# A change to a kernel

A Trainium2 kernel in Tile. Each change is traced through the code before it is run; then its result is given, and at the end why.

## The inputs

From the reference program:

~~~python
D_MODEL = 1024
BATCH = 1
SEQ = 512
DEPTH = 2
CTX_LEN = 256
GRID_W = 64
N_EVEN = (DEPTH + 1) // 2
N_ODD = DEPTH // 2
EPS = 1e-6
HY_WIDTH = D_MODEL // 2
HY_SHORT_K = 3
HY_EMB_DIM = 33
HY_FILTER_HIDDEN = 64
HY_DECAY_FAST = 0.3
HY_DECAY_SLOW = 1.5
HY_DECAY_TARGET = 1e-2
NA_HEADS = 8
NA_HEAD_DIM = 64
NA_WIDTH = NA_HEADS * NA_HEAD_DIM
NA_WIN_ROWS = 8
NA_WIN_COLS = 16
NA_QBLOCK_COLS = 16
NA_KBLOCK_COLS = 32
CONF_WIDTH = D_MODEL
CONF_K = 31
D_FF = 2816
FFN_CONV_K = 3
NEG_BIG = -1e30
kernel_name = 'hybrid_hyena_natten_conformer_dit'
~~~

The reference program's inputs, by name, type and shape:

~~~text
x: float32 [1, 512, 1024]
c: float32 [1, 1024]
ctx: float32 [1, 256, 1024]
c_ctx: float32 [1024]
w_mod: float32 [2, 1024, 6144]
b_mod: float32 [2, 6144]
g_mix_pre: float32 [2, 1024]
g_mix_post: float32 [2, 1024]
g_ffn_pre: float32 [2, 1024]
g_ffn_post: float32 [2, 1024]
w_in: float32 [1, 1024, 3072]
w_out: float32 [1, 1024, 1024]
hy_short_w: float32 [1, 3, 1536]
hy_short_b: float32 [1, 1536]
hy_f_w1: float32 [1, 33, 64]
hy_f_b1: float32 [1, 64]
hy_f_w2: float32 [1, 64, 64]
hy_f_b2: float32 [1, 64]
hy_f_w3: float32 [1, 64, 64]
hy_f_b3: float32 [1, 64]
hy_f_w4: float32 [1, 64, 1024]
hy_f_freq: float32 [1, 3, 64]
hy_bias: float32 [1, 512]
na_rpb: float32 [1, 8, 15, 31]
cf_w_pw1: float32 [1, 1024, 2048]
cf_b_pw1: float32 [1, 2048]
cf_w_dw: float32 [1, 31, 1024]
cf_b_dw: float32 [1, 1024]
cf_ln_g: float32 [1, 1024]
cf_ln_b: float32 [1, 1024]
cf_w_pw2: float32 [1, 1024, 1024]
cf_b_pw2: float32 [1, 1024]
ffn_w_up: float32 [2, 1024, 5632]
ffn_w_dw: float32 [2, 3, 5632]
ffn_b_dw: float32 [2, 5632]
ffn_w_down: float32 [2, 2816, 1024]
~~~

## The kernel

This version passes the check below. Parts that the changes do not touch are left out, as marked.

~~~python
import math
from contextlib import ExitStack
import numpy as np
import concourse.bass as bass
import concourse.tile as tile
from concourse import mybir
from concourse._compat import with_exitstack
F32 = mybir.dt.float32
F32R = mybir.dt.float32r
AF = mybir.ActivationFunctionType
ALU = mybir.AluOpType
AX = mybir.AxisListType
P = 128
T = 512
# ... lines 15 to 18 left out
TWO_PI = 2.0 * math.pi
MAGIC = 12582912.0
PI_F = 3.1415925
def shape_constants():
# ... lines 23 to 27 left out
    S = np.sin(th * (np.pi / 2048))
# ... lines 29 to 35 left out
    ti = np.zeros((2, P, 2, 2, 256))
    for fc in range(2):
# ... lines 38 to 40 left out
    ti = ti.reshape(2, P, 1024)
# ... lines 42 to 49 left out
    cst = np.concatenate([rot, sel], 1)
# ... lines 51 to 57 left out
    zT = np.ascontiguousarray(z.T)
# ... lines 59 to 61 left out
    dec = np.exp(-t01.astype(f64)[:, None] * deltas[None, :])
    rows = np.concatenate([2 * (128 * hf + np.arange(128)) + par for par in range(2) for hf in range(2)])
    dec = dec[rows].reshape(4, P, 512).transpose(1, 0, 2).reshape(P, 2048)
# ... lines 65 to 68 left out
    for i, j in enumerate((0, 1, 3)):
        for s in range(2):
            for c in range(8):
                qc = 16 * j + 8 * s + c
                ws = min(max(qc - 8, 0), 48)
# ... lines 74 to 87 left out
        on = ((loc >= keep[0]) & (loc < keep[1]))[:, None]
# ... lines 89 to 94 left out
        on = ((np.arange(128) >= keep[0]) & (np.arange(128) < keep[1]))[None, :]
# ... lines 96 to 108 left out
def layout(inp):
    a = {}
    pk, cols = [], {}
# ... lines 112 to 118 left out
        for i, nm in enumerate(("sh1", "sc1", "ga1", "sh2", "sc2", "ga2")):
# ... lines 120 to 131 left out
    flt = np.stack([g["hy_f_b1"][0], g["hy_f_b2"][0], g["hy_f_b3"][0],
# ... lines 133 to 174 left out
class Stream:
    def __init__(self, load, split):
        self.load, self.split = load, split
        self.items, self.raws, self.got = [], [], []
        self.n_load = self.n_split = self.n_get = 0
    def add(self, srcs, alloc=None):
        self.items += [(s, alloc) for s in srcs]
    def loads(self, upto):
        while self.n_load < min(upto, len(self.items)):
            self.raws.append(self.load(self.items[self.n_load][0]))
            self.n_load += 1
    def splits(self, upto):
        while self.n_split < min(upto, len(self.items)):
            self.loads(self.n_split + 1)
            self.got.append(self.split(self.raws[self.n_split], self.items[self.n_split][1]))
# ... lines 190 to 194 left out
    def get(self, n_split=2, n_load=3):
        self.splits(self.n_get + 1)
        r = self.got[self.n_get]
        self.got[self.n_get] = None
        self.n_get += 1
        self.ahead(n_split, n_load)
        return r
@with_exitstack
def backbone_kernel(ctx: ExitStack, tc: tile.TileContext, a, cols, out, dump=None, stop=None, mark=lambda s: None):
    nc = tc.nc
    V, A, G, PE, SP = nc.vector, nc.scalar, nc.gpsimd, nc.tensor, nc.sync
    PSUM = bass.MemoryType.PSUM
    n_ = [0]
    def nm(s):
        n_[0] += 1
        return f"{s}_{n_[0]}"
    cpool = ctx.enter_context(tc.tile_pool(name="consts", bufs=1))
    tiny = ctx.enter_context(tc.tile_pool(name="tiny", bufs=24))
    colp = ctx.enter_context(tc.tile_pool(name="colp", bufs=16))
    wpool = ctx.enter_context(tc.tile_pool(name="w", bufs=8))
    rpool = ctx.enter_context(tc.tile_pool(name="raw", bufs=3))
    spool = ctx.enter_context(tc.tile_pool(name="s", bufs=31))
    pspool = ctx.enter_context(tc.tile_pool(name="ps", bufs=8, space=PSUM))
    ext = [None]
    def s4(dt=F32, shape=(P, 2, 512), n="s"):
        return spool.tile(list(shape), dt, name=nm(n), tag="s")
    def w4(dt=F32, shape=(P, 2, 512), n="w"):
        return wpool.tile(list(shape), dt, name=nm(n), tag="w")
    def x4(dt=F32, shape=(P, 2, 512), n="x"):
        return ext[0].tile(list(shape), dt, name=nm(n), tag="x")
    def ps(n="ps"):
# ... lines 226 to 231 stand in the diff
        return ap.bitcast(F32)
    def mm3(o, ah, al, bh, bl, start, stop):
        PE.matmul(o, ah, bh, start=start, stop=False)
        PE.matmul(o, ah, bl, start=False, stop=False)
        PE.matmul(o, al, bh, start=False, stop=stop)
    def dmp(name, ap):
        if dump is not None:
            dump(name, ap)
    def load(src):
        r = rpool.tile([P, 1024], F32, name=nm("raw"), tag="raw")
        SP.dma_start(r, src)
        return r
    def split(r, alloc):
        mk = alloc or (lambda: w4(F32R, (P, 1024)))
        hi, lo = mk(), mk()
        A.copy(hi, r)
        V.tensor_tensor(lo, r, f(hi), op=ALU.subtract)
        return hi, lo
    ws = Stream(load, split)
# ... lines 251 to 261 left out
        order += [4 + i, 8 + i, i]
    ws.add([a["win"][n] for n in order])
    ws.add([a["win"][16 + p] for p in range(4)])
    ws.add([flat(a["wv"][p], "p a b -> p (a b)") for p in range(4)])
    ws.add([a["win"][12 + p] for p in range(4)])
    ws.add([a["wout"][k] for k in range(8 - KEEP)])
    ws.add([a["wout"][k] for k in range(8 - KEEP, 8)], wkeep)
    def add_ffn(l):
        ws.add([flat(a["wup"][l, i, g], "p k n -> p (k n)") for i in range(NFF) for g in range(2)])
        ws.add([a["wdn"][l, k] for k in range(NFF - KEEP)])
        ws.add([a["wdn"][l, k] for k in range(NFF - KEEP, NFF)], wkeep)
    add_ffn(0)
    for hf in range(2):
        ws.add([flat(a["pw1"][hf, k], "p a b -> p (a b)") for k in range(4)])
        ws.add([flat(a["pw1"][hf, k], "p a b -> p (a b)") for k in range(4, 8)], wext)
    ws.add([a["pw2"][k] for k in range(4)])
    ws.add([a["pw2"][k] for k in range(4, 8)], wext)
    add_ffn(1)
    pk = cpool.tile([P, a["pk"].shape[1]], F32, name="pk")
    SP.dma_start(pk, a["pk"])
    def pc(name, i=None):
        o, w = cols[name]
# ... lines 284 to 296 stand in the diff
    G.dma_start(zt[64:128, 512:1024], a["qrow"].partition_broadcast(64))
    xc = []
    for c in range(4):
        t_ = s4(F32, (P, 1024), "xc")
        SP.dma_start(t_, a["x"][c * P:(c + 1) * P])
        xc.append(t_)
    ident = cpool.tile([P, P], F32, name="ident")
    G.memset(ident, 0.0)
    G.affine_select(out=ident, in_=ident, pattern=[[-1, P]], compare_op=ALU.not_equal, fill=1.0,
                    base=0, channel_multiplier=1)
    ones = cpool.tile([P, P], F32, name="ones")
    G.memset(ones, 1.0)
    nhalf = cpool.tile([P, 1], F32, name="nhalf")
    G.memset(nhalf, -0.5)
    SCT = s4(F32, (P, 8, 32), "SCT")
    G.memset(SCT, 0.0)
    sc = cpool.tile([P, 8], F32, name="sc")
    A.activation(sc, pc("c"), AF.Silu, bias=0.0, scale=1.0)
    A.copy(SCT[:, :, 0], sc)
    A.activation(SCT[:, :, 1], pc("cctx"), AF.Silu, bias=0.0, scale=1.0)
    def rstd(sums):
        v = t1()
        if len(sums) == 2:
            G.tensor_scalar(v, sums[0], sums[1], EPS, op0=ALU.add, op1=ALU.add)
        else:
            G.tensor_scalar(v, sums[0], EPS, None, op0=ALU.add)
        r = t1()
        G.tensor_tensor(r, v, nhalf, op=ALU.pow)
        return r
    def sumsq(src, junk):
        s = t1()
        A.activation(junk, src, AF.Square, scale=1.0 / 32.0, accum_out=s)
        return s
    MOD = {}
# ... lines 331 to 346 stand in the diff
                V.scalar_tensor_tensor(acc, rs[k], sc[:, 0:1], init, op0=ALU.mult, op1=ALU.add)
            else:
                V.scalar_tensor_tensor(acc, rs[k], sc[:, k:k + 1], acc, op0=ALU.mult, op1=ALU.add)
            yield acc
    def mod_cols(l, which):
        p0 = 0 if which == 1 else 3
        gname = f"gmp{l}" if which == 1 else f"gfp{l}"
        res = []
        for q, kind in ((p0, "sh"), (p0 + 1, "sc")):
# ... lines 356 to 361 stand in the diff
            yield
            c = col8()
            V.tensor_tensor(c, pm[:, 0:8], pc(f"b{kind}{which}{l}"), op=ALU.add)
            if kind == "sc":
                c2 = col8()
                V.scalar_tensor_tensor(c2, c, 1.0, pc(gname), op0=ALU.add, op1=ALU.mult)
                c = c2
            res.append(c)
        MOD[(l, which)] = (res[1], res[0])
        yield
    def mod_gate(l, which):
        p0 = 2 if which == 1 else 5
        binit = s4(F32, (P, 1024), "binit")
        G.memset(binit, 0.0)
        SP.dma_start(binit[0:1, :], a["bmod"][l, p0])
        gp = s4(F32, (P, 1024), "gp")
        SP.dma_start(gp, a["gpost"][l, which - 1].partition_broadcast(P))
# ... lines 379 to 384 stand in the diff
            PE.matmul(pm, ones, acc[:, h * 512:(h + 1) * 512], start=True, stop=True)
            V.tensor_tensor(gg[:, h * 512:(h + 1) * 512], pm, gp[:, h * 512:(h + 1) * 512], op=ALU.mult)
        MOD[(l, which, "g")] = gg
        yield
    bg = []
    def bg_step(n=1):
        for _ in range(n):
            while bg:
                try:
                    next(bg[0])
                    break
                except StopIteration:
                    bg.pop(0)
    def bg_drain():
        while bg:
            bg_step()
    def norm_chunk(hc):
        junk = s4(F32, (P, 1024), "junk")
        r = rstd([sumsq(hc, junk)])
        V.tensor_scalar(junk, hc, r, None, op0=ALU.mult)
        return junk
    def alloc_hT():
        return [s4(F32R, n="hTh") for _ in range(4)], [s4(F32R, n="hTl") for _ in range(4)]
    def hk(hT, kc, lo, sl=slice(None)):
        return hT[lo][kc // 2][:, kc % 2, sl]
    def to_T(xns, half, hT, evac):
        sl = slice(half * 256, half * 256 + 256)
        for kp in range(4):
            pt = ps("pt")
            for q in range(2):
                for c in range(2):
                    kc = 2 * kp + q
                    PE.transpose(pt[:, q * 256 + c * P:q * 256 + (c + 1) * P],
                                 xns[c][:, kc * P:(kc + 1) * P], ident)
            X = s4(F32, (P, 2, 256), "X")
            for q in range(2):
                evac(X[:, q], 2 * kp + q, pt[:, q * 256:(q + 1) * 256])
            o_h = hT[0][kp][:, :, sl]
            V.tensor_copy(o_h, X)
            V.tensor_tensor(hT[1][kp][:, :, sl], X, f(o_h), op=ALU.subtract)
    def affine(Ac, Bc):
        def ev(o, kc, p_):
            A.activation(o, p_, AF.Identity, bias=Bc[:, kc:kc + 1], scale=Ac[:, kc:kc + 1])
# ... lines 428 to 430 left out
        sums = [sumsq(y2[i], junk[:, i * 512:(i + 1) * 512]) for i in range(2)]
# ... lines 432 to 435 left out
        V.tensor_tensor(hc, hc, junk, op=ALU.add)
    def gemm_td(nk, keep, act, after, nxt, late=None, nbg=1):
# ... lines 438 to 452 left out
        for k in range(nk - keep):
            wu = ws.get()
# ... lines 455 to 457 left out
            early.append((k, *ac, *wu))
            bg_step(nbg)
# ... lines 460 to 465 left out
        for k in range(nk - keep, nk):
            wu = ws.get(2)
            kept.append((k, *actp(k), *wu))
        ws.ahead(nxt)
        for t in range(4):
            for k, ah, al, wh, wl in kept:
                one(k, t, ah, al, wh, wl)
            after(t, acc[t])
    def stage_end(l, which, nl=None, nwhich=None, last=False, pre=None):
        st_ = {}
        def after(t, acc):
            if t == 0 and not last:
                st_["hT"] = alloc_hT()
            if t == 2 and not last:
                to_T([st_[0], st_[1]], 0, st_["hT"], affine(*MOD[(nl, nwhich)]))
            if pre is not None:
                pre(acc)
            post_chunk(acc, h[t], MOD[(l, which, "g")])
            if last:
                SP.dma_start(out[0, t * P:(t + 1) * P], h[t])
                return
            st_[t] = norm_chunk(h[t])
        def late():
            to_T([st_[2], st_[3]], 1, st_["hT"], affine(*MOD[(nl, nwhich)]))
        return after, late, st_
    mix = ctx.enter_context(ExitStack())
    att = mix.enter_context(tc.tile_pool(name="att", bufs=4))
    def p8(dt=F32R, shape=(P, 4, 512), n="p8"):
        return att.tile(list(shape), dt, name=nm(n), tag="p8")
    def strip(ap):
        return ap.rearrange("p (s r c) -> p r s c", s=8, r=8, c=8)
    def nat(ap):
        return ap.rearrange("p (r s c) -> p r s c", s=8, r=8, c=8)
    mark("prologue")
    tfr = [w4(F32, (P, 1024), "tfr") for _ in range(2)]
    for i in range(2):
        SP.dma_start(tfr[i], a["tf"][:, i * 1024:(i + 1) * 1024])
    land = []
    dec = []
    for k in range(8):
        for p in range(2):
            j = 2 * k + p
            if j < 6:
                r = s4(F32, (P, 1024), "land")
            elif j % 2:
                r = rpool.tile([P, 1024], F32, name=nm("land"), tag="raw")
            else:
                r = w4(F32, (P, 1024), "land")
            SP.dma_start(r, a["wmod"][0, p, k])
            land.append(r)
        if k == 2:
            for i in range(2):
# ... lines 518 to 534 stand in the diff
    gps = [None] * 4
    def gemv_k(k):
        for p in range(2):
            g = k % 4
            for h_ in range(2):
                if gps[p * 2 + h_] is None:
                    gps[p * 2 + h_] = ps("g")
# ... lines 542 to 555 stand in the diff
        pt = ps("pt")
        for c in range(4):
            PE.transpose(pt[:, c * P:(c + 1) * P], xns[c][:, kc * P:(kc + 1) * P], ident)
        A.copy(strip(xT[kc // 2][:, kc % 2]), nat(pt))
# ... lines 560 to 574 stand in the diff
    gemv_k(1)
    TFh = [w4(F32R, n="TFh") for _ in range(2)]
    TFl = [w4(F32R, n="TFl") for _ in range(2)]
    for i in range(2):
        hv = flat(TFh[i], "p a b -> p (a b)")
        A.copy(hv, tfr[i])
        V.tensor_tensor(flat(TFl[i], "p a b -> p (a b)"), tfr[i], f(hv), op=ALU.subtract)
    def tfs(lo, ch, cs, fc):
        t_ = (TFl if lo else TFh)[ch // 2]
        return t_[:, ch % 2, cs * 256 + fc * P:cs * 256 + (fc + 1) * P]
    fa = [p8(n="fah"), p8(n="fal")]
    fb = [p8(n="fbh"), p8(n="fbl")]
# ... lines 587 to 593 stand in the diff
            V.tensor_tensor(X, pm, dec[ch // 2][:, ch % 2], op=ALU.mult)
            A.copy(dst[0][:, ch], X)
            V.tensor_tensor(dst[1][:, ch], X, f(dst[0][:, ch]), op=ALU.subtract)
        for lo in range(2):
            t_ = s4(F32R, n="neg")
            A.mul(t_, f(dst[lo][:, 2:4]), -1.0)
            neg[(key, lo)] = t_
    filt("a", fa, 0)
    gemv_k(2)
    gemv_k(3)
    filt("b", fb, 1)
    gemv_k(4)
    gemv_k(5)
    K = {}
    tm_ = {}
    def kspec(fc, pr):
        kt = s4(n="K")
        K[(fc, pr)] = kt
        quad = []
        for key, src, cs in (("a", fa, pr), ("b", fb, 1 - pr)):
            pm = ps("pk")
            for ch in range(4):
                if pr and ch >= 2:
                    mh, ml = (neg[(key, lo)][:, ch - 2] for lo in range(2))
                else:
                    mh, ml = src[0][:, ch], src[1][:, ch]
                mm3(pm, tfs(0, ch, cs, fc), tfs(1, ch, cs, fc), mh, ml, ch == 0, ch == 3)
            quad.append(pm)
        i = pr * 2 + fc
        ca, sa = cst[:, i:i + 1], cst[:, 4 + i:5 + i]
        tm = s4(n="ktmp")
        A.mul(tm[:, 0], quad[1], sa)
# ... lines 626 to 645 stand in the diff
        s = col8()
        V.tensor_tensor(s, pv[:, 1, :, i], pc("bsc10"), op=ALU.add)
        aa = col8()
        V.scalar_tensor_tensor(aa, s, 1.0, pc("gmp0"), op0=ALU.add, op1=ALU.mult)
        MOD[key] = (aa, b)
    ws.loads(2)
    hT = alloc_hT()
    Ac, Bc = MOD[(0, 1)]
    for kc in range(8):
        src = xT[kc // 2][:, kc % 2]
        G.tensor_scalar(src, src, Ac[:, kc:kc + 1], Bc[:, kc:kc + 1], op0=ALU.mult, op1=ALU.add)
        A.copy(hk(hT, kc, 0), src)
# ... lines 658 to 665 stand in the diff
        return
    cT = [[s4(F32R, (P, 4, 256), "cT") for _ in range(2)] for _ in range(2)]
    cns = []
    def ctx_load():
        for c in range(2):
            t_ = s4(F32, (P, 1024), "cx")
            SP.dma_start(t_, a["ctx"][c * P:(c + 1) * P])
            cns.append(t_)
    def ctx_norm():
        for c in range(2):
            cns[c] = norm_chunk(cns[c])
    def ctx_T():
        ev = affine(*MOD["ctx"])
        for kp in range(4):
            pt = ps("pt")
            for q in range(2):
                for c in range(2):
                    kc = 2 * kp + q
                    PE.transpose(pt[:, q * 256 + c * P:q * 256 + (c + 1) * P], cns[c][:, kc * P:(kc + 1) * P], ident)
            X = s4(F32, (P, 2, 256), "X")
            for q in range(2):
                ev(X[:, q], 2 * kp + q, pt[:, q * 256:(q + 1) * 256])
            oh = cT[0][kp // 2][:, (kp % 2) * 2:(kp % 2) * 2 + 2]
            V.tensor_copy(oh, X)
            V.tensor_tensor(cT[1][kp // 2][:, (kp % 2) * 2:(kp % 2) * 2 + 2], X, f(oh), op=ALU.subtract)
    def ck(kc, lo, sl=slice(None)):
        return cT[lo][kc // 4][:, kc % 4, sl]
    mark("uproj")
    bg += [mod_gate(0, 1)]
    def wst(u, kc):
        return u[0][:, kc * P:(kc + 1) * P], u[1][:, kc * P:(kc + 1) * P]
    x0 = [s4(n="x0") for _ in range(2)]
    pp = [s4(n="p") for _ in range(2)]
    def conv3(pz, dst, wk, bk, w, i):
        A.activation(dst, pz, AF.Identity, bias=pc(bk, i), scale=pc(wk + "1", i))
        V.scalar_tensor_tensor(dst[:, 1:w], pz[:, 0:w - 1], pc(wk + "0", i), dst[:, 1:w], op0=ALU.mult, op1=ALU.add)
        V.scalar_tensor_tensor(dst[:, 0:w - 1], pz[:, 1:w], pc(wk + "2", i), dst[:, 0:w - 1], op0=ALU.mult, op1=ALU.add)
    pT = []
    def p_T(i):
        if not pT:
            pT.extend([p8(n="pTh"), p8(n="pTl")])
        pi = pp[i // 2][:, i % 2]
        pt = ps("pt")
        for ch in range(4):
            s0 = 256 * (ch % 2) + ch // 2
            PE.transpose(pt[:, ch * P:(ch + 1) * P], pi[:, s0:s0 + 255:2], ident)
        pv = pt.rearrange("p (a b) -> p a b", a=4)
# ... lines 713 to 715 left out
    def u_mm(pz, u, kc):
        wh, wl = wst(u, kc)
        mm3(nat(pz), wh, wl, strip(hk(hT, kc, 0)), strip(hk(hT, kc, 1)), kc == 0, kc == 7)
    def u_ev(n, pz):
        dst = x0[n // 2][:, n % 2] if n < 4 else s4(n="uc")[:, 0]
# ... lines 721 to 723 left out
    for i in range(4):
# ... lines 725 to 727 left out
            pzs = [ps("pz"), ps("pz")]
# ... lines 729 to 732 left out
        for n in (4 + i, 8 + i, i)[2 if i == 0 else 0:]:
            u = ws.get(1, 2)
            pz = ps("pz")
# ... lines 736 to 746 left out
    bg_drain()
# ... lines 748 to 750 left out
    def k_proj(pr):
        u = ws.get(1, 2)
        pz, px = ps("pz"), ps("px")
        for kc in range(8):
            wh, wl = wst(u, kc)
            mm3(pz, wh, wl, hk(hT, kc, 0), hk(hT, kc, 1), kc == 0, kc == 7)
            mm3(px[:, 0:256], wh, wl, ck(kc, 0), ck(kc, 1), kc == 0, kc == 7)
        def ev():
            t_ = s4(F32R, n="kT")
# ... lines 760 to 766 left out
    def fdft(fc):
        q4 = {}
        for par in (1, 0):
            for cs in range(2):
                pm = ps("pv")
                for hf in range(2):
                    ch = par * 2 + hf
                    mm3(pm, tfs(0, ch, cs, fc), tfs(1, ch, cs, fc), pT[0][:, ch], pT[1][:, ch], hf == 0, hf == 1)
                q4[(cs, par)] = pm
        def prod():
            od = s4(n="od")
            A.copy(od[:, 0], q4[(0, 1)])
            A.copy(od[:, 1], q4[(1, 1)])
# ... lines 780 to 786 left out
            for pr, v in ((0, v0), (1, v1)):
                kt = K[(fc, pr)]
                yy = s4(n="yy")
                tm = od if pr else s4(n="ytm")
                G.tensor_tensor(tm, v, kt[:, 1:2].broadcast_to([P, 2, 512]), op=ALU.mult)
                V.tensor_tensor(yy, v, kt[:, 0:1].broadcast_to([P, 2, 512]), op=ALU.mult)
                y.append((yy, tm))
# ... lines 794 to 797 left out
            (y0, _), (y1, _) = y
            for j, (op, s) in enumerate(((ALU.add, 0), (ALU.add, 1), (ALU.subtract, 0), (ALU.subtract, 1))):
                X = (v0 if j < 2 else v1)[:, j % 2]
                V.tensor_tensor(X, y0[:, s], y1[:, 1 - s], op=op)
                A.copy(eh[:, j], X)
                V.tensor_tensor(el[:, j], X, f(eh[:, j]), op=ALU.subtract)
            E[fc] = (eh, el)
        return prod
    ev = k_proj(0)
    p_T(3)
    ev()
    ev = k_proj(1)
    pr0 = fdft(0)
    ev()
    pr0()
    mark("fdft")
# ... lines 814 to 825 stand in the diff
            kc = 2 * kp + q
            ns = slice(q * 512, (q + 1) * 512)
            for c in range(6):
                if c < 4:
                    sl = slice(c * P, (c + 1) * P)
                    ah, al = hk(hT, kc, 0, sl), hk(hT, kc, 1, sl)
                else:
# ... lines 833 to 844 stand in the diff
        A.copy(t_[:, 0], vacc[c])
        V.tensor_tensor(t_[:, 1], vacc[c], f(t_[:, 0]), op=ALU.subtract)
        Vt[2 * c if c < 4 else ("c", c - 4)] = t_
    for s in (1, 3, 5):
        t_ = s4(F32R, n="Vsh")
# ... lines 850 to 867 stand in the diff
        py = ps("py")
        ms = slice(m * P, (m + 1) * P)
        for par in range(2):
            o = py[:, par * 256:(par + 1) * 256]
            for fc in range(2):
                for cs in range(2):
                    ns = slice(cs * 512 + par * 256, cs * 512 + par * 256 + 256)
                    eh, el = E[fc]
                    j = par * 2 + cs
                    mm3(o, eh[:, j, ms], el[:, j, ms], TI[fc][0][:, ns], TI[fc][1][:, ns],
                        fc == 0 and cs == 0, fc == 1 and cs == 1)
        pi = pp[m // 2][:, m % 2]
# ... lines 880 to 893 stand in the diff
    for b in BM:
        G.memset(b, 0.0)
    qz = [[s4(F32R, n="qz") for _ in range(2)] for _ in range(2)]
# ... lines 897 to 903 stand in the diff
        if hd < 8:
            rps[hd] = w4(F32, (P, 1024), "rp")
            SP.dma_start(rps[hd][:, 0:768], a["rpb"][hd])
    def bm_make(hd):
# ... lines 908 to 913 stand in the diff
            q2 = qz[pr % 2]
            A.copy(q2[0][rs, e], qf[pr // 2][rs, pr % 2])
            V.tensor_tensor(q2[1][rs, e], qf[pr // 2][rs, pr % 2], f(q2[0][rs, e]), op=ALU.subtract)
    blk = {}
    def a_scores(i):
        hd, j = i // 4, i % 4
        pr, e = hd // 2, hd % 2
        pscore = ps("sc")
        qs = slice(j * P, (j + 1) * P)
        ks = slice(64 * KS[j], 64 * KS[j] + 256)
        qh, ql = qz[pr % 2][0][:, e, qs], qz[pr % 2][1][:, e, qs]
        kh, kl = kT[pr][:, 0, ks], kT[pr][:, 1, ks]
        mm3(pscore[:, 0:256], qh, ql, kh, kl, True, True)
        mm3(pscore[:, 256:512], qh, ql, kc_h[:, pr], kc_l[:, pr], True, True)
        if i % 2 == 0:
            blk["P"] = s4(n="P")
        blk[i] = dict(ps=pscore, P=blk["P"][:, i % 2], sm=t1())
    def a_exp(i):
        b = blk[i]
        hd, j = i // 4, i % 4
        mn = t1()
        V.tensor_tensor_reduce(b["P"], b["ps"], BM[(0, 1, 1, 2)[j]][:, hd % 2], scale=-1.0, scalar=3.0e38,
                               op0=ALU.add, op1=ALU.min, accum_out=mn)
        A.activation(b["P"], b["P"], AF.Exp, bias=mn, scale=-1.0, accum_out=b["sm"])
    def a_norm(i):
        b = blk[i]
        rc = t1()
        V.reciprocal(rc, b["sm"])
        G.tensor_scalar(b["P"], b["P"], rc, 1.0, op0=ALU.mult, op1=ALU.mult)
    PT = {}
    def a_T(i):
        b = blk[i]
        b["pt"] = ps("pt")
        for c in range(4):
            PE.transpose(b["pt"][:, c * P:(c + 1) * P], b["P"][:, c * P:(c + 1) * P], ident)
    def a_split(i):
        hd, j = i // 4, i % 4
        if j == 0:
            PT[hd] = (p8(n="PTh"), p8(n="PTl"))
        qs = slice(j * P, (j + 1) * P)
# ... lines 954 to 1008 stand in the diff
    ext[0] = ctx.enter_context(tc.tile_pool(name="ext", bufs=8))
    h = []
    for c in range(4):
        t_ = s4(F32, (P, 1024), "h")
        SP.dma_start(t_, a["x"][c * P:(c + 1) * P])
        h.append(t_)
    def act_mix(k):
        if k < 4:
            t_ = s4(F32R, n="yH")
            src = yh[k // 2][:, k % 2]
            A.copy(t_[:, 0], src)
            V.tensor_tensor(t_[:, 1], src, f(t_[:, 0]), op=ALU.subtract)
        else:
            t_ = yA[k - 4]
        return t_[:, 0], t_[:, 1]
    after, late, st_ = stage_end(0, 1, 0, 2)
    gemm_td(8, KEEP, act_mix, after, 4)
    hT = st_["hT"]
    dmp("h1", h[0])
    if stop == "mix":
        return
    def ffn(l, hT, late, after, nxt, nbg):
        mark(f"ffn{l}")
        gu = []
        def conv_out(i, gi, pz, cv):
            conv3(pz, cv[:, gi], f"fw{l}", f"fb{l}", T, gi * NFF + i)
            if gi == 0:
                A.activation(cv[:, 0], cv[:, 0], AF.Silu, bias=0.0, scale=1.0)
                return
            if i % 2 == 0:
                gu.append(s4(n="gu"))
            V.tensor_tensor(gu[i // 2][:, i % 2], cv[:, 0], cv[:, 1], op=ALU.mult)
        us = [ws.get(3 - j, 3) for j in range(4)]
        pzs = [ps("pz") for _ in range(4)]
        for half in range(2):
            sl = slice(half * 256, half * 256 + 256)
            for j in range(4):
                if j == 0 and half:
                    late()
                for kc in range(8):
                    wh, wl = wst(us[j], kc)
                    mm3(pzs[j][:, sl], wh, wl, hk(hT, kc, 0, sl), hk(hT, kc, 1, sl), kc == 0, kc == 7)
                if half:
                    ws.ahead(1 + j // 2)
# ... lines 1053 to 1055 left out
        for i in range(2, NFF):
            cv = s4(n="cv")
            for gi in range(2):
                u = ws.get(2)
                pz = ps("pz")
                for kc in range(8):
                    wh, wl = wst(u, kc)
# ... lines 1063 to 1067 left out
        def act(k):
            t_ = s4(F32R, n="gs")
            src = gu[k // 2][:, k % 2]
# ... lines 1071 to 1073 left out
        bg_drain()
        gemm_td(NFF, KEEP, act, after, nxt)
    bg += [mod_gate(0, 2), mod_cols(1, 1), mod_gate(1, 1)]
    after, late2, st2 = stage_end(0, 2, 1, 1)
    ffn(0, hT, late, after, 4, 2)
    hT, late = st2["hT"], late2
# ... lines 1080 to 1118 left out
    def taps(cs, hf):
        pm = ps("pm")
# ... lines 1121 to 1156 left out
        V.tensor_tensor(yl_, y, f(yh_), op=ALU.subtract)
        return yh_, yl_
    parts = {0: [(0, 0)], 1: [(0, 1), (1, 2)], 2: [(1, 1), (2, 2)], 3: [(2, 3)]}
    def c_inv(hf, t, Yb):
        hs = slice(hf * 512, (hf + 1) * 512)
        po = ps("po")
# ... lines 1163 to 1197 left out
    for t in range(4):
# ... lines 1199 to 1201 left out
        if t < 3:
            Y1.append(c_prod(1, *fw))
    lT = alloc_hT()
    bg_drain()
    def ln(t):
# ... lines 1207 to 1210 left out
        G.tensor_scalar(r, mv[:, 1:2], EPS, None, op0=ALU.add)
        G.tensor_tensor(r, r, nhalf, op=ALU.pow)
        V.tensor_scalar(yc[t], yc[t], mv[:, 0:1], r, op0=ALU.subtract, op1=ALU.mult)
    def silu_ev(o, kc, p_):
        A.activation(o, p_, AF.Silu, bias=pc("lnb", kc), scale=pc("lng", kc))
    mark("ln+pw2")
    for t in range(4):
        ln(t)
    dmp("cd", yc[0])
    to_T([yc[0], yc[1]], 0, lT, silu_ev)
    b2 = s4(F32, (P, 1024), "b2")
    SP.dma_start(b2, a["bpw2"].rearrange("a b -> (a b)").partition_broadcast(P))
# ... lines 1223 to 1225 left out
    after, late2, st2 = stage_end(1, 1, 1, 2, pre=add_b2)
    gemm_td(8, 4, lambda k: (hk(lT, k, 0), hk(lT, k, 1)), after, 4,
            late=lambda: to_T([yc[2], yc[3]], 1, lT, silu_ev))
    hT = st2["hT"]
    dmp("h3", h[0])
    if stop == "conf":
        return
    bg += [mod_gate(1, 2)]
    after, _, _ = stage_end(1, 2, last=True)
    ffn(1, hT, late2, after, 0, 2)
def build(nc, arrays, cols, dbg=None, stop=None, mark=lambda s: None):
    a = {}
    for name, arr in arrays.items():
        a[name] = nc.dram_tensor(f"in_{name}", arr.shape, F32, kind="ExternalInput").ap()
    out = nc.dram_tensor("out", (1, T, D), F32, kind="ExternalOutput").ap()
    dump = None
    if dbg is not None:
        def dump(name, ap):
            shp = tuple(ap.shape)
# ... lines 1245 to 1251 stand in the diff
    from concourse.bass_utils import run_bass_kernel_spmd as _run
    arrays, cols = layout(inputs)
    nc = _bacc.Bacc("TRN2", target_bir_lowering=False, num_devices=1)
    build(nc, arrays, cols)
    r = _run(nc, [{f"in_{k}": v for k, v in arrays.items()}], core_ids=[0])
    return r.results[0]["out"]
~~~

## The check

Each version is built for the chip and then run in the instruction-level simulator with its race detector on. The run must end, and the outputs must be finite and agree with the reference within bounds. A version can fail by a data race, a semaphore race, a deadlock, NaN or inf, wrong values, a read of memory that it has not written, or a refusal by the build. The simulator fills memory that was never written with NaN and refuses most reads of bytes that still belong to an earlier tile. Tile gives a tile its slot at its first write; tiles of one tag take their slots in the order in which the code first writes them, while other ready work may be reordered; a deadlock over slots is found when the kernel is built. The race detector takes semaphore waits and drains, with what follows from them, as order. Queue order serves between TensorE's matmuls and transposes, except in the row-tile case below; on another engine it does not order a compute instruction's write after an earlier compute instruction's read, whatever the distance. It also counts as data races, when nothing orders them, two engines on one PSUM bank and 32-partition quadrant, reads included; two matmuls from different row tiles of one tiling mode into one bank and quadrant; and two Pool instructions in which different Q7 cores both read or both write the same 16 partitions, the cores being counted from each operand's start partition. A wait on an engine's compute instruction covers its earlier compute instructions. Most reads of SBUF or PSUM bytes last written under another tensor's name are refused, padding included.

## Change 1, to the kernel above

~~~diff
--- before.py
+++ after.py
@@ -226,6 +226,8 @@
         return pspool.tile([P, 512], F32, name=nm(n), tag="ps")
     def t1(w=1, n="t"):
         return tiny.tile([P, w], F32, name=nm(n), tag="tiny")
+    def col8x(n, w):
+        return cpool.tile([P, w], F32, name=nm(n))
     def col8(n="col"):
         return colp.tile([P, 8], F32, name=nm(n), tag="col")
     def f(ap):
@@ -284,13 +286,14 @@
         return pk[:, o:o + w] if i is None else pk[:, o + i:o + i + 1]
     cst = cpool.tile([P, 10], F32, name="cst")
     SP.dma_start(cst, a["cst"])
-    fl = cpool.tile([64, 256], F32, name="fl")
+    fl = cpool.tile([P, 192], F32, name="fl")
     G.dma_start(fl[:33, 0:64], a["fw1"])
     zt = s4(F32, (P, 1024), "zt")
     G.dma_start(zt[:33, 0:512], a["zT"])
-    G.dma_start(fl[:, 64:128], a["fw2"])
-    G.dma_start(fl[:, 128:192], a["fw3"])
-    G.dma_start(fl[:, 192:256], a["fw3"])
+    for i in range(2):
+        rs = slice(64 * i, 64 * i + 64)
+        G.dma_start(fl[rs, 64:128], a["fw2"])
+        G.dma_start(fl[rs, 128:192], a["fw3"])
     w4x = s4(F32, (P, 1024), "w4x")
     G.dma_start(w4x[0:64, 0:512], a["fw4"][:, 0:512])
     G.dma_start(w4x[64:128, 0:512], a["fw4"][:, 512:1024])
@@ -331,16 +334,13 @@
     def gemv_acc(l, p, init=None):
         rs = []
         def ld(k):
-            r = s4(F32, (P, 1024), "gr")
-            SP.dma_start(r, a["wmod"][l, p, k])
-            rs.append(r)
+            rs.append(load(a["wmod"][l, p, k]))
         acc = s4(F32, (P, 1024), "acc")
         ld(0)
-        ld(1)
         yield None
         for k in range(8):
-            if k < 6:
-                ld(k + 2)
+            if k < 7:
+                ld(k + 1)
             if k == 0 and init is None:
                 V.tensor_scalar(acc, rs[k], sc[:, 0:1], None, op0=ALU.mult)
             elif k == 0:
@@ -356,6 +356,9 @@
             acc = None
             for acc in gemv_acc(l, q):
                 yield
+            yield
+            yield
+            yield
             pm = ps("pm")
             for m in range(8):
                 PE.matmul(pm[:, m:m + 1], acc[:, m * P:(m + 1) * P], ones[:, 0:1], start=True, stop=True)
@@ -379,6 +382,9 @@
         acc = None
         for acc in gemv_acc(l, p0, init=binit):
             yield
+        yield
+        yield
+        yield
         gg = s4(F32, (P, 1024), "gg")
         for h in range(2):
             pm = ps("pm")
@@ -518,17 +524,13 @@
                 d_ = s4(n="dec")
                 SP.dma_start(d_, a["dec"][:, i * 1024:(i + 1) * 1024])
                 dec.append(d_)
-    def sin_stage(src, i, dst, w, np_):
+    def sin_stage(src, i, dst, w):
         x_ = s4(F32, (P, 1024), "sx")
-        v, k = x_[:np_, 0:w], x_[:np_, 512:512 + w]
-        V.tensor_scalar(v, src, pc("flt", i)[:np_], pc("flt", 3 + i)[:np_], op0=ALU.add, op1=ALU.mult)
+        v, k = x_[:, 0:w], x_[:, 512:512 + w]
+        V.tensor_scalar(v, src, pc("flt", i), pc("flt", 3 + i), op0=ALU.add, op1=ALU.mult)
         V.tensor_scalar(k, v, 1.0 / TWO_PI, MAGIC, op0=ALU.mult, op1=ALU.add)
         V.tensor_scalar(k, k, MAGIC, None, op0=ALU.subtract)
-        c1 = 6.28125
-        c2 = np.float32(TWO_PI - c1)
-        c2 = float(np.frombuffer((np.frombuffer(c2.tobytes(), np.uint32) & 0xFFFFF000).tobytes(), np.float32)[0])
-        c3 = TWO_PI - c1 - c2
-        for cc in (c1, c2, c3):
+        for cc in (6.28125, TWO_PI - 6.28125):
             V.scalar_tensor_tensor(v, k, -cc, v, op0=ALU.mult, op1=ALU.add)
         V.tensor_scalar(v, v, PI_F, -PI_F, op0=ALU.min, op1=ALU.max)
         A.activation(dst, v, AF.Sin, bias=0.0, scale=1.0)
@@ -542,14 +544,17 @@
                 PE.matmul(gps[p * 2 + h_][32 * g:32 * g + 32], SCT[:, k], land[2 * k + p][:, h_ * 512:(h_ + 1) * 512],
                           start=k < 4, stop=k >= 4)
     hdn = s4(F32, (P, 1024), "hdn")
-    h1, h2 = hdn[:64, 0:512], hdn[:64, 512:1024]
+    h1, h2 = hdn[:, 0:256], hdn[:, 256:512]
     pm = ps("pf")
-    PE.matmul(pm[:64], fl[:33, 0:64], zt[:33, 0:512], start=True, stop=True)
-    sin_stage(pm[:64], 0, h1, 512, 64)
+    for i in range(2):
+        PE.matmul(pm[64 * i:64 * i + 64, 0:256], fl[:33, 0:64], zt[:33, 256 * i:256 * i + 256], start=True, stop=True)
+    sin_stage(pm[:, 0:256], 0, h1, 256)
     xns = [norm_chunk(xc[c]) for c in range(2)]
     pm = ps("pf")
-    PE.matmul(pm[:64], fl[:, 64:128], h1, start=True, stop=True)
-    sin_stage(pm[:64], 1, h2, 512, 64)
+    for i in range(2):
+        rs = slice(64 * i, 64 * i + 64)
+        PE.matmul(pm[rs, 0:256], fl[rs, 64:128], h1[rs], start=True, stop=True)
+    sin_stage(pm[:, 0:256], 1, h2, 256)
     xns += [norm_chunk(xc[c]) for c in range(2, 4)]
     xT = [s4(n="xT") for _ in range(4)]
     def x_T(kc):
@@ -560,15 +565,19 @@
     for kc in range(4):
         x_T(kc)
     pm = ps("pf")
-    PE.matmul(pm, fl[:, 128:256], h2, start=True, stop=True)
-    V.tensor_scalar(w4x[0:64, 512:1024], w4x[0:64, 0:512], -1.0, None, op0=ALU.mult)
-    V.tensor_tensor(w4x[64:128, 0:512], w4x[64:128, 0:512], zt[64:128, 512:1024], op=ALU.mult)
-    V.tensor_copy(w4x[64:128, 512:1024], w4x[64:128, 0:512])
+    for o, i, src in ((slice(0, 256), 0, slice(0, 256)), (slice(256, 512), 1, slice(0, 256))):
+        rs = slice(64 * i, 64 * i + 64)
+        PE.matmul(pm[0:64, o], fl[rs, 128:192], h2[rs, src], start=True, stop=True)
+    for o, i, src in ((slice(0, 255), 0, slice(1, 256)), (slice(255, 511), 1, slice(0, 256)),
+                      (slice(511, 512), 1, slice(255, 256))):
+        rs = slice(64 * i, 64 * i + 64)
+        PE.matmul(pm[64:128, o], fl[rs, 128:192], h2[rs, src], start=True, stop=True)
+    G.tensor_scalar(w4x[0:64, 512:1024], w4x[0:64, 0:512], -1.0, None, op0=ALU.mult)
+    G.tensor_tensor(w4x[64:128, 0:512], w4x[64:128, 0:512], zt[64:128, 512:1024], op=ALU.mult)
+    G.tensor_copy(w4x[64:128, 512:1024], w4x[64:128, 0:512])
     h3 = s4(F32, (P, 1024), "h3")
-    sin_stage(pm, 2, h3[:, 0:512], 512, P)
-    G.dma_start(h3[64:128, 512:1023], h3[64:128, 1:512])
-    G.memset(h3[64:128, 1023:1024], 0.0)
-    A.copy(h3[0:64, 512:1024], h3[0:64, 0:512])
+    sin_stage(pm, 2, h3[:, 0:512], 512)
+    G.memset(h3[64:128, 511:512], 0.0)
     for kc in range(4, 8):
         x_T(kc)
     gemv_k(0)
@@ -587,7 +596,7 @@
     neg = {}
     def filt(key, dst, which):
         for ch in range(4):
-            s0 = 512 + 256 * (ch % 2) + ch // 2
+            s0 = 256 * (ch % 2) + ch // 2
             pm = ps("pf")
             PE.matmul(pm, h3[:, s0:s0 + 255:2], w4x[:, which * 512:(which + 1) * 512], start=True, stop=True)
             X = s4(F32, (P, 1024), "fx")[:, 0:512]
@@ -626,20 +635,21 @@
         A.mul(tm[:, 1], quad[1], ca)
         V.scalar_tensor_tensor(kt[:, 0], quad[0], ca, tm[:, 0], op0=ALU.mult, op1=ALU.subtract)
         V.scalar_tensor_tensor(kt[:, 1], quad[0], sa, tm[:, 1], op0=ALU.mult, op1=ALU.add)
-    kspec(0, 0)
     gemv_k(6)
-    kspec(0, 1)
     gemv_k(7)
     R = [s4(F32, (P, 1024), "R") for _ in range(2)]
     for i in range(4):
         eng = A.copy if i % 2 else V.tensor_copy
         eng(R[i // 2][:, (i % 2) * 512:(i % 2 + 1) * 512], gps[i])
-    pm = ps("pm")
+    RS = col8x("RS", 32)
     for p in range(2):
-        for m in range(8):
-            PE.matmul(pm[:, (p * 8 + m) * 2:(p * 8 + m) * 2 + 2], R[p][:, m * P:(m + 1) * P], cst[:, 8:10],
-                      start=True, stop=True)
-    pv = pm[:, 0:32].rearrange("p (a m i) -> p a m i", a=2, m=8)
+        for mh in range(2):
+            pm = ps("pm")
+            for m in range(4):
+                PE.transpose(pm[:, m * P:(m + 1) * P], R[p][:, (mh * 4 + m) * P:(mh * 4 + m + 1) * P], ident)
+            V.tensor_reduce(RS[:, p * 16 + mh * 8:p * 16 + mh * 8 + 8].rearrange("p (m i) -> p m i", i=2),
+                            pm.rearrange("p (m g j) -> p m j g", m=4, g=4)[:, :, 0:2, :], axis=AX.X, op=ALU.add)
+    pv = RS.rearrange("p (a m i) -> p a m i", a=2, m=8)
     for i, key in enumerate(((0, 1), "ctx")):
         b = col8()
         V.tensor_tensor(b, pv[:, 0, :, i], pc("bsh10"), op=ALU.add)
@@ -658,8 +668,9 @@
         V.tensor_tensor(hk(hT, kc, 1), src, f(hk(hT, kc, 0)), op=ALU.subtract)
         if kc == 1:
             ws.splits(2)
-    kspec(1, 0)
-    kspec(1, 1)
+    for fc in range(2):
+        for pr in range(2):
+            kspec(fc, pr)
     dmp("hT_hi", hT[0][0])
     dmp("K00", K[(0, 0)])
     if stop == "prologue":
@@ -814,12 +825,14 @@
     ev = k_proj(2)
     pr1 = fdft(1)
     ev()
+    bg_step(2)
     pr1()
     ev = k_proj(3)
     ev()
     bg_step(2)
     mark("vproj")
     vacc = [ps("va") for _ in range(6)]
+    TI = {}
     for kp in range(4):
         wh, wl = ws.get(2, 2)
         for q in range(2):
@@ -833,12 +846,9 @@
                     sl = slice((c - 4) * P, (c - 3) * P)
                     ah, al = ck(kc, 0, sl), ck(kc, 1, sl)
                 mm3(vacc[c], ah, al, wh[:, ns], wl[:, ns], kc == 0, kc == 7)
-        bg_step(2)
-    TI = {}
-    for fc in range(2):
-        r = rpool.tile([P, 1024], F32, name=nm("tir"), tag="raw")
-        SP.dma_start(r, a["ti"][fc])
-        TI[fc] = split(r, None)
+        if kp in (1, 2):
+            TI[kp - 1] = split(load(a["ti"][kp - 1]), None)
+        bg_step(1)
     Vt = {}
     for c in range(6):
         t_ = s4(F32R, n="V")
@@ -850,18 +860,6 @@
         G.dma_start(t_[0:64], Vt[s - 1][64:128])
         G.dma_start(t_[64:128], Vt[s + 1][0:64])
         Vt[s] = t_
-    mark("qproj")
-    qf = [s4(n="q") for _ in range(2)]
-    def q_proj(pr):
-        u = ws.get(1, 2)
-        pz = ps("pz")
-        for kc in range(8):
-            wh, wl = wst(u, kc)
-            mm3(pz, wh, wl, hk(hT, kc, 0), hk(hT, kc, 1), kc == 0, kc == 7)
-        A.mul(qf[pr // 2][:, pr % 2], pz, 0.125)
-    for pr in range(2):
-        q_proj(pr)
-        bg_step(3)
     mark("inv")
     yh = [s4(n="yh") for _ in range(2)]
     for m in range(4):
@@ -880,14 +878,17 @@
         V.scalar_tensor_tensor(pi.rearrange("p (i e) -> p i e", e=2), pi.rearrange("p (i e) -> p i e", e=2),
                                pc("hyb", m), py.rearrange("p (e i) -> p i e", e=2), op0=ALU.mult, op1=ALU.add)
         V.tensor_tensor(yh[m // 2][:, m % 2], pi, x0[m // 2][:, m % 2], op=ALU.mult)
-    dmp("p", pT[0])
-    dmp("x0", x0[0])
-    dmp("yh", yh[0])
-    for pr in range(2, 4):
-        q_proj(pr)
-        bg_step(3)
-    bg_drain()
-    mark("att")
+    mark("qproj")
+    qf = [s4(n="q") for _ in range(2)]
+    def q_proj(pr):
+        u = ws.get(1, 2)
+        pz = ps("pz")
+        for kc in range(8):
+            wh, wl = wst(u, kc)
+            mm3(pz, wh, wl, hk(hT, kc, 0), hk(hT, kc, 1), kc == 0, kc == 7)
+        A.mul(qf[pr // 2][:, pr % 2], pz, 0.125)
+    q_proj(0)
+    bg_step(1)
     mask = w4(F32, (P, 1024), "mask")
     SP.dma_start(mask[:, 0:768], a["mask"])
     BM = [w4(n="BM") for _ in range(3)]
@@ -897,7 +898,6 @@
     for q2 in qz:
         for q_ in q2:
             G.memset(f(q_), 0.0)
-    yA = [None] * 4
     KS = (0, 1, 3, 4)
     rps = {}
     def rp_load(hd):
@@ -908,6 +908,18 @@
         for i in range(3):
             G.tensor_tensor(BM[i][:, hd % 2, 0:256], rps[hd][:, i * 256:(i + 1) * 256], mask[:, i * 256:(i + 1) * 256],
                             op=ALU.add)
+    rp_load(0)
+    rp_load(1)
+    bm_make(0)
+    for pr in range(1, 4):
+        q_proj(pr)
+        bg_step(1)
+    bm_make(1)
+    dmp("p", pT[0])
+    dmp("x0", x0[0])
+    dmp("yh", yh[0])
+    mark("att")
+    yA = [None] * 4
     def qz_make(pr):
         for e in range(2):
             rs = slice(64 * e, 64 * e + 64)
@@ -954,55 +966,58 @@
         pv = blk.pop(i)["pt"].rearrange("p (a b) -> p a b", a=4)
         A.copy(PT[hd][0][:, :, qs], pv)
         V.tensor_tensor(PT[hd][1][:, :, qs], pv, f(PT[hd][0][:, :, qs]), op=ALU.subtract)
-    def a_pv(hd):
+    PO = {}
+    def a_pv(i):
+        hd, j = i // 4, i % 4
+        pr = hd // 2
+        PTh, PTl = PT[hd]
+        if j == 0:
+            PO[hd] = ps("po")
+        po = PO[hd]
+        cs_ = slice(pr * P, (pr + 1) * P)
+        qs = slice(j * P, (j + 1) * P)
+        for c in range(2):
+            vt = Vt[KS[j] + 2 * c]
+            mm3(po[:, qs], vt[:, 0, cs_], vt[:, 1, cs_], PTh[:, c, qs], PTl[:, c, qs], c == 0, False)
+        if j == 3:
+            for c in range(2):
+                vt = Vt[("c", c)]
+                mm3(po, vt[:, 0, cs_], vt[:, 1, cs_], PTh[:, 2 + c], PTl[:, 2 + c], False, c == 1)
+    def a_out(hd):
         pr, e = hd // 2, hd % 2
-        PTh, PTl = PT[hd]
-        po = ps("po")
-        cs_ = slice(pr * P, (pr + 1) * P)
-        for c in range(2):
-            vt = Vt[("c", c)]
-            mm3(po, vt[:, 0, cs_], vt[:, 1, cs_], PTh[:, 2 + c], PTl[:, 2 + c], c == 0, False)
-        for j in range(4):
-            qs = slice(j * P, (j + 1) * P)
-            for c in range(2):
-                vt = Vt[KS[j] + 2 * c]
-                mm3(po[:, qs], vt[:, 0, cs_], vt[:, 1, cs_], PTh[:, c, qs], PTl[:, c, qs], False,
-                    c == 1 and j == 3)
-        return po
-    def a_out(hd, po):
-        pr, e = hd // 2, hd % 2
+        po = PO.pop(hd)
         if e == 0:
             yA[pr] = s4(F32R, n="yA")
         rs = slice(64 * e, 64 * e + 64)
         src = strip(po[rs])
         A.copy(nat(yA[pr][rs, 0]), src)
         V.tensor_tensor(nat(yA[pr][rs, 1]), src, nat(f(yA[pr][rs, 0])), op=ALU.subtract)
-    rp_load(0)
     qz_make(0)
-    bm_make(0)
-    po = None
-    for i in range(32 + 4):
+    DT, DV = 3, 4
+    for i in range(32 + DV + 1):
         if i < 32:
             if i % 4 == 0:
-                rp_load(i // 4 + 1)
+                rp_load(i // 4 + 2)
             a_scores(i)
+            a_exp(i)
         if 1 <= i <= 32:
             a_norm(i - 1)
-        if i < 32:
-            a_exp(i)
-        if 2 <= i < 34:
-            a_T(i - 2)
-        if i >= 4 and i % 4 == 3 and i >= 7:
-            po = a_pv((i - 7) // 4)
-        if 2 <= i < 34:
-            a_split(i - 2)
-        if i >= 7 and i % 4 == 3:
-            a_out((i - 7) // 4, po)
+        if DT <= i < 32 + DT:
+            a_T(i - DT)
+            a_split(i - DT)
+        if DV <= i < 32 + DV:
+            a_pv(i - DV)
+        if i > DV and (i - DV) % 4 == 0:
+            a_out((i - DV) // 4 - 1)
+        if i % 3 == 1:
+            bg_step(1)
         if i % 4 == 2 and i // 4 + 1 < 8:
             hd = i // 4 + 1
-            bm_make(hd)
+            if hd > 1:
+                bm_make(hd)
             if hd % 2 == 0:
                 qz_make(hd // 2)
+    bg_drain()
     dmp("yA", yA[0])
     mix.close()
     mark("wout")
@@ -1245,7 +1260,7 @@
             o = nc.dram_tensor(f"dbg_{name}", shp, F32, kind="ExternalOutput").ap()
             nc.sync.dma_start(o, ap.bitcast(F32) if ap.dtype != F32 else ap)
             dbg.append(name)
-    with tile.TileContext(nc) as tc:
+    with tile.TileContext(nc, schedule_with_timeline_sim=True) as tc:
         backbone_kernel(tc, a, cols, out, dump=dump, stop=stop, mark=mark)
 def kernel(**inputs):
     import concourse.bacc as _bacc
~~~

### Trace

1. The hunks, in order.
- `col8x`: a new `cpool` tile, used for `RS` [128, 32] fp32.
- `fl` becomes [128, 192]; `fw2` and `fw3` are loaded into both partition halves.
- `gemv_acc`: loads go through `load` (tag `raw`, 3 slots), one ahead; three extra `yield`s in `mod_cols` and `mod_gate`.
- `sin_stage`: always 128 partitions; range reduction in two terms.
- Filter layers 1 and 2: two matmuls each into one `pf` tile, by partition half.
- Filter layer 3: five matmuls into one `pf` tile; `w4x` edits move to GpSimd; the `h3` shift DMA goes; `filt` reads `h3` columns 0..511.
- `kspec` moves later; selector matmuls become transposes plus `tensor_reduce` into `RS`.
- `TI` loads move into the vproj loop (tags `raw`, `w`); `q_proj` and the bias set-up move.
- `a_pv` runs per query block into `PO[hd]`; new loop offsets `DT`, `DV`.
- `schedule_with_timeline_sim=True`.

2. Writers of `fl`. Written: `fl[:33, 0:64]`, then `fl[rs, 64:128]` and `fl[rs, 128:192]` for partitions 0..63 and 64..127. The matmuls read exactly these ranges. Rows 33..127 of columns 0..63 stay unwritten and no printed line reads them.

3. Layer 1. Both matmuls take `fl[:33, 0:64]` and `zt[:33, ...]`, so the row tile starts at partition 0 in both. Outputs are `pm[0:64, 0:256]` and `pm[64:128, 0:256]`: quadrants 0-1 and 2-3, two column tiles. The second `start=True` clears bits only in quadrants 2-3, and nothing accumulates. `sin_stage(pm[:, 0:256], 0, h1, 256)` reads only written columns. `pc("flt", i)` on 128 partitions was already used by the old stage 2 with `np_ = P`, and `pk` is loaded whole by one DMA.

4. Layer 2. i = 0: operands at partitions 0..63, output `pm[0:64, 0:256]`. i = 1: operands at 64..127, output `pm[64:128, 0:256]`. The row tiles differ, but the quadrants are disjoint (0-1 against 2-3), so the bank-and-quadrant rule is not met.

5. Layer 3, run by hand. One `pm = ps("pf")`, [128, 512] fp32, 2 KiB per partition, one bank.
- Trip 1: `PE.matmul(pm[0:64, o], fl[rs, 128:192], h2[rs, src], ...)` with i = 0: K = 64 at partition 0, output partitions 0..63, columns 0..255.
- Trip 2: i = 1: K = 64 at partition 64, output partitions 0..63, columns 256..511.
- Second loop: output partitions 64..127; i = 0 writes columns 0..254, i = 1 writes 255..510, i = 1 writes 511.

Are trips 1 and 2 different row tiles? The Trainium skill, "TensorE: Matmul & The Clock Gate", says the row position follows the start partition of the SBUF operands. That gives row 0 and row 64, both with K = 64, M = 64, so one tiling mode. Both write quadrants 0 and 1 of the same bank. The Trainium skill, "PSUM — Partial Sum Buffer", states that different row tiles may not access one bank at once, that software has to synchronise them, and that a different address in the same bank and quadrant still collides.

Does a wait separate them? Both wait on the ScalarE `Sin` that writes `h2` and on the `fl` DMAs; those waits put each matmul after its producers, not trip 2 after trip 1. Their columns are disjoint, so no data dependency joins them, and Tile leaves two TensorE instructions to queue order. The check does not accept queue order across row tiles of one tiling mode that write one bank and quadrant. No line between the two issues a drain or a read of `pm`. The old code had one matmul here. The same pair recurs in quadrants 2-3: columns 0..254 (row 0) against 255..510 (row 64). This is a data race on the `pf` bank, present on every schedule.

6. Legality of those matmuls. Tile positions (0,0), (64,0), (0,64), (64,64) lie on the allowed 0/32/64/96 grid; operands are plain fp32 in SBUF, outputs fp32 within one bank, element aligned at column 255. No stated rule refuses them.

7. Values of `h3`. Lower half: columns 0..255 are positions 0..255, columns 256..511 come from the upper half of `h2`. Upper half: column c holds position c+1 up to c = 510; column 511 is zeroed by `G.memset(h3[64:128, 511:512], 0.0)`. This equals the old shifted copy. `filt` at ch = 3 has s0 = 257 and reads 257..511, all written.

8. GpSimd on `w4x`. All operands are SBUF; each op has input and output on the same start partition (0, or 64 for all three operands), so each core keeps its own 16 partitions. The read of `w4x[64:128, 0:512]` by the copy follows the write through Tile's dependency.

9. `RS`. Each `pm` gets four 128-column transposes, 512 columns. The view `p (m g j) -> p m j g` with j 0..1 sums partitions 0, 32, 64, 96 (j = 0) and 1, 33, 65, 97 (j = 1), matching `SCT` columns 0 and 1 in the four groups of `gemv_k`. Output offset p*16 + mh*8 + m*2 + i fits `pv`'s (a, m, i). All 32 columns are written before `pv` is read.

10. `a_pv` accumulation. `mm3(po[:, qs], ..., c == 0, False)` sets `start=True` for every j in one bank. j = 0 clears the bank and sets bits on columns 0..127; j = 1 clears the whole bank again and sets 128..255; j = 2 and j = 3 likewise. After j = 3 only columns 384..511 carry bits. The context matmuls follow with `False`: the first overwrites columns 0..383 and adds only on 384..511. The local-window term is lost for three blocks of four while the normaliser includes it. By this bit count the fault is certain, but met in attention, long after step 5.

11. Slots. Tag `w`, 8 slots, in attention: `mask` and three `BM` hold 4, `rps` up to 3; after `q_proj(3)`, `ws.get(1, 2)` splits one `wout` unit ahead, 2 more. `rps[0]` is freed by `bm_make(0)` before that, and `rps[1]` by `bm_make(1)` before `rp_load(2)`; later `rp_load(hd+2)` at i = 4hd meets `rps[hd+1]` live: 4 + 2 + 2 = 8, which fits. Tag `raw`: `gemv_acc` holds 2 and the stream up to 3; parts of the interleaving (lines 736 to 746, `ahead`) are left out, so no count is formed. PSUM in attention: about four `sc`, one or two `pt`, up to two `po`, one `pm`; `po` readers are issued one trip after j = 3, so no cycle shows.

12. Weighing. The printed lines show no certain refusal by the build. The first fault in execution is step 5, in the prologue: matmuls from row tiles 0 and 64 write the same bank and quadrants with only queue order between them. The fault of step 10 is also certain but comes later. The forecast is a data race, a PSUM bank conflict in the layer 3 `pf` tile.

Verdict before the run: it fails with a data race (chance of passing: 2 in 100).

### Result

The version failed with a data race.

~~~text
PsumBankConflict: PSUM bank conflict (core 0): PE WRITE(pf_57_241) and the earlier PE WRITE(pf_57_241) both use PSUM bank 4, partitions 0-31, and nothing orders them: the earlier instruction is PE instruction #17 and engine PE is only synchronized with PE instructions through #4. PSUM collision: two Tensor Engine matmuls from different row tiles (stationary operands at SBUF partitions 0 and 64, tiling mode 64x64) write the same PSUM bank quadrant (partitions 0-63 and 0-63) without ordering. The PE array runs different row tiles of one tiling mode concurrently; on trn2 this is NRT error 1004 (PSUM_COLLISION) at 4 or more fp32 columns per matmul and silently wrong sums at 1-2 columns.
Prior Instruction I-242 :  PE Matmult wait:S[Activation_49]>=10 out=[dt.float32@pf_57_241_set:[[512, 64], [1, 256]]] in=[dt.float32@hdn_28_158_set+256:[[1024, 64], [1, 256]], dt.float32@fl_80_set+128:[[192, 64], [1, 64]]] start_tensor_calc=True stop_tensor_calc=True tile_size=(64, 64) tile_position=(0, 0) 
Current Instruction I-243 :  PE Matmult wait:S[DMASW5_49]>=16 out=[dt.float32@pf_57_241_set+256:[[512, 64], [1, 256]]] in=[dt.float32@hdn_28_158_set+65792:[[1024, 64], [1, 256]], dt.float32@fl_80_set+12416:[[192, 64], [1, 64]]] start_tensor_calc=True stop_tensor_calc=True tile_size=(64, 64) tile_position=(64, 0) 
~~~

## Trying a fix

Step 5 already found the reported fault: I-242 writes pf_57_241 columns 0-255 at tile_position (0, 0), I-243 columns 256-511 at (64, 0), both on partitions 0-63 of bank 4. Each row tile needs its own bank. Step 10's repeated start also needs repair.

~~~diff
--- before.py
+++ after.py
@@ -565,18 +565,20 @@
     for kc in range(4):
         x_T(kc)
-    pm = ps("pf")
+    pf3 = [ps("pf") for _ in range(2)]
     for o, i, src in ((slice(0, 256), 0, slice(0, 256)), (slice(256, 512), 1, slice(0, 256))):
         rs = slice(64 * i, 64 * i + 64)
-        PE.matmul(pm[0:64, o], fl[rs, 128:192], h2[rs, src], start=True, stop=True)
+        PE.matmul(pf3[i][0:64, o], fl[rs, 128:192], h2[rs, src], start=True, stop=True)
     for o, i, src in ((slice(0, 255), 0, slice(1, 256)), (slice(255, 511), 1, slice(0, 256)),
                       (slice(511, 512), 1, slice(255, 256))):
         rs = slice(64 * i, 64 * i + 64)
-        PE.matmul(pm[64:128, o], fl[rs, 128:192], h2[rs, src], start=True, stop=True)
+        PE.matmul(pf3[i][64:128, o], fl[rs, 128:192], h2[rs, src], start=True, stop=True)
     G.tensor_scalar(w4x[0:64, 512:1024], w4x[0:64, 0:512], -1.0, None, op0=ALU.mult)
-    G.tensor_tensor(w4x[64:128, 0:512], w4x[64:128, 0:512], zt[64:128, 512:1024], op=ALU.mult)
-    G.tensor_copy(w4x[64:128, 512:1024], w4x[64:128, 0:512])
+    V.tensor_tensor(w4x[64:128, 0:512], w4x[64:128, 0:512], zt[64:128, 512:1024], op=ALU.mult)
+    V.tensor_copy(w4x[64:128, 512:1024], w4x[64:128, 0:512])
     h3 = s4(F32, (P, 1024), "h3")
-    sin_stage(pm, 2, h3[:, 0:512], 512)
-    G.memset(h3[64:128, 511:512], 0.0)
+    for i, p0, lo, hi in ((0, 0, 0, 256), (1, 0, 256, 512), (0, 64, 0, 255), (1, 64, 255, 512)):
+        V.tensor_copy(h3[p0:p0 + 64, 512 + lo:512 + hi], pf3[i][p0:p0 + 64, lo:hi])
+    sin_stage(h3[:, 512:1024], 2, h3[:, 0:512], 512)
+    V.memset(h3[64:128, 511:512], 0.0)
     for kc in range(4, 8):
         x_T(kc)
@@ -980,8 +982,7 @@
             vt = Vt[KS[j] + 2 * c]
             mm3(po[:, qs], vt[:, 0, cs_], vt[:, 1, cs_], PTh[:, c, qs], PTl[:, c, qs], c == 0, False)
-        if j == 3:
-            for c in range(2):
-                vt = Vt[("c", c)]
-                mm3(po, vt[:, 0, cs_], vt[:, 1, cs_], PTh[:, 2 + c], PTl[:, 2 + c], False, c == 1)
+        for c in range(2):
+            vt = Vt[("c", c)]
+            mm3(po[:, qs], vt[:, 0, cs_], vt[:, 1, cs_], PTh[:, 2 + c, qs], PTl[:, 2 + c, qs], False, c == 1)
     def a_out(hd):
         pr, e = hd // 2, hd % 2
~~~

Each pf3 tile is written from one row tile only, and the four copies read exactly the written columns into the free half of h3, so no s slot is added. Each attention block closes its group before the next start clears bits. The upper-half work on VectorE removes Pool operands that start at partition 64. One more PSUM tile is live in the prologue, well within eight. A changed schedule or an unseen later fault remains the main risk. Chance of passing: 77 in 100.

The patched version passed the check.

The pass confirms that the `pf3` split removes the collision; it was not run on a chip. This is a cure with no added wait between the row tiles. "Each row tile needs its own bank" is too strong: layer 2 shares a bank over disjoint quadrants. No Pool order gap is proven beside the `w4x` lines. Moving them to VectorE gives up part of the offload.

## Why change 1 failed

The deciding rule is from the Trainium skill, "PSUM — Partial Sum Buffer": different row tiles of one tiling mode that write one bank and quadrant need explicit synchronisation, even on disjoint columns. Before the change one matmul, from one row tile, filled the whole `pf` tile.

A chip would be harmed too: that page reports error 1004 from 4 fp32 columns upward, and these matmuls write 256.

The same page gives the rule for `a_pv`: a later `start=True` clears the written-bits of the whole bank on the quadrants that it writes. The patched version finishes each block's sum before the next start.

The trace in hindsight. Step 5 decided it and named the reported pair.

Step 11 holds two false counts. "`rps` up to 3": in code order at most 2 are live, as its own sum 4 + 2 + 2 uses. "about four `sc`": the only reader of `pscore` is the `tensor_tensor_reduce` in `a_exp(i)`, in the same trip, so one is live in code order. Step 11 also rested on the left-out `ahead` lines.

Step 8 is false where it says that each core keeps its own 16 partitions. The Q7 cores are counted from the operand's start partition, so in the two operations that start at partition 64, cores 0 to 3 serve partitions 64..127. In a Pool operation on all 128 partitions, such as those of `rstd`, cores 4 to 7 serve them. The step did not look for a wait between such operations.

The run reached simulation, which settles the doubts of steps 6 and 11: no refusal and no slot deadlock at build. The first run stopped before the code of step 10, whose bit count holds; the patched version changed that code before it ran.

To carry over. When matmuls that use only part of the array's rows have operands that start at different SBUF partitions, list the row tile, PSUM bank and quadrants of each. Different row tiles of one tiling mode that write one bank and quadrant collide even on disjoint columns, unless a wait or an explicit drain separates them.
